# Transformer block with adaptive normalisation, attention, convolution and routed experts

A Trainium2 kernel in Tile, and a series of changes to it. Each change is traced through the code, then its result is given.

The kernel processes 256 tokens of width 1024 through adaptive normalisation, attention and convolution branches with gates, an output projection, and a 32-expert layer done in eight rounds (`NQ = NE // 4`) of four experts each. `pump` sends weight blocks from `stream` in list order into slots taken from `free`; `slot` finds a block through `where`, and `release` returns its slot and pumps again. The tensor engine accumulates in eight PSUM banks named `B[0]` to `B[7]`, the vector and scalar engines evacuate them, and small generator tasks are stepped at most once per unit by `run_units`. The code fixes the issue order under `tc.manual_schedule()`, while the framework derives the waits from the tiles each instruction reads and writes. In the expert part `dispatch`, `up`, `down` and `combine` run per round, `ga2` scales the expert output, and `ACC` collects the result.

## The inputs

The reference program's inputs, by name, type and shape:

~~~text
x: float32 [1, 256, 1024]
c: float32 [1, 1024]
w_ada: float32 [1, 1024, 6144]
b_ada: float32 [1, 6144]
g_norm1: float32 [1, 1024]
g_norm2: float32 [1, 1024]
w_in: float32 [1, 1024, 5120]
g_q: float32 [1, 64]
g_k: float32 [1, 64]
conv_w: float32 [1, 3, 512]
conv_b: float32 [1, 512]
w_pa: float32 [1, 512, 1024]
w_pb: float32 [1, 512, 1024]
w_o: float32 [1, 1024, 1024]
w_rg: float32 [1, 1024, 4]
b_rg: float32 [1, 4]
w_re: float32 [1, 1024, 32]
b_re: float32 [1, 32]
w1: float32 [1, 32, 1024, 512]
w3: float32 [1, 32, 1024, 512]
w2: float32 [1, 32, 512, 1024]
~~~

## The kernel

This version passes the check below. Parts that the changes do not touch are left out, as marked.

~~~python
from contextlib import ExitStack
import numpy as np
import concourse.bass as bass
import concourse.tile as tile
from concourse import mybir
from concourse._compat import with_exitstack
F32 = mybir.dt.float32
FR = mybir.dt.float32r
BF = mybir.dt.bfloat16
I32 = mybir.dt.int32
U32 = mybir.dt.uint32
AF = mybir.ActivationFunctionType
OP = mybir.AluOpType
AX = mybir.AxisListType
T = 256
D = 1024
DK = D // 128
NH = 8
HD = 64
RH = 8
NE = 32
NG = 4
EG = 8
DE = 512
CAP = 32
NQ = NE // 4
Q_OVER = 2
EPS = 1e-6
NEG = -1.0e30
OFF = -1000.0
RING = 12
ST = 4
FIRST = ("sc0 sh0 qk0 sc1 qk1 sh1 qk2 sc2 qk3 sh2 qk4 sc3 qk5 sh3 qk6 qk7").split()
@with_exitstack
def block_kernel(ctx, tc, A, out):
    nc = tc.nc
    PE, V, S, G, SY = nc.tensor, nc.vector, nc.scalar, nc.gpsimd, nc.sync
    const = ctx.enter_context(tc.tile_pool(name="const", bufs=1))
    ring = ctx.enter_context(tc.tile_pool(name="ring", bufs=1))
    psum = ctx.enter_context(tc.tile_pool(name="psum", bufs=1, space=bass.MemoryType.PSUM))
    ctx.enter_context(tc.manual_schedule())
    def dram(name, off, ap):
        t = A[name]
        return bass.AP(tensor=t.tensor, offset=t.offset + off, ap=ap)
    PS = [psum.tile([128, 512], F32, name=f"ps{i}") for i in range(8)]
    slots = [ring.tile([128, 4, 512], F32, name=f"slot{i}") for i in range(RING)]
    free = list(range(RING))
    lent = {}
    where = {}
    stream = []
    sent = [0]
    def cols256(s):
        return s.rearrange("p a n -> p (a n)").rearrange("p (k n) -> p k n", k=8)
    def cols128(s):
        return s.rearrange("p a (b n) -> p (a b) n", n=128)
    def pump(limit=None):
        while sent[0] < (limit or len(stream)):
            n = sent[0]
            fit = [i for i in free if i in lent and n <= lent[i]] or [i for i in free if i not in lent]
            if not fit:
                return
            free.remove(fit[0])
            key, src = stream[n]
            where[key] = fit[0]
            d = slots[fit[0]]
            if key.startswith("qkv"):
                d = d[:, :3, :]
            elif key[:4] in ("sc1.", "sh1."):
                d = cols256(d)
            elif key.startswith("last"):
                d = cols128(d)
            SY.dma_start(d, src)
            sent[0] += 1
    def slot(key):
        assert key in where, key
        return slots[where[key]]
    def release(key):
        free.append(where.pop(key))
        pump()
    def ada_piece(i):
        for h in range(2):
            stream.append((f"ada{i}.{h}", dram("w_ada", 512 * i + 512 * h * 6 * D,
                                               [[6 * D, 128], [128 * 6 * D, 4], [1, 512]])))
    def in_piece(i, halves=(0, 1)):
        for h in halves:
            stream.append((f"in{i}.{h}", dram("w_in", 512 * i + 512 * h * 5 * D,
                                              [[5 * D, 128], [128 * 5 * D, 4], [1, 512]])))
    SH1, SC1, GA1, SH2, SC2, GA2 = 0, 2, 4, 6, 8, 10
    SPREAD = (GA1, GA1 + 1)
    QI, KI, VI, XBI, BGI, CGI, GI = 0, 1, 2, 3, 4, 5, 6
    for nm in FIRST:
        i = int(nm[2:])
        if nm[0] == "q":
            stream.append((f"qkv.{i}", dram("w_in", i * 128 * 5 * D, [[5 * D, 128], [512, 3], [1, 512]])))
        else:
            stream.append((f"{nm[:2]}1.{i}", dram("w_ada", 512 * (SC1 if nm[:2] == "sc" else SH1) + 256 * i,
                                                  [[6 * D, 128], [128 * 6 * D, 8], [1, 256]])))
    for piece, i in ((in_piece, CGI), (ada_piece, GA1), (in_piece, XBI), (ada_piece, GA1 + 1), (in_piece, BGI),
                     (ada_piece, SC2), (in_piece, GI), (ada_piece, SC2 + 1), (in_piece, GI + 1), (ada_piece, SH2),
                     (in_piece, GI + 2), (ada_piece, SH2 + 1), (in_piece, GI + 3)):
# ... lines 101 to 105 left out
    for nm in ("w_pa", "w_pb"):
        for h in range(2):
            stream.append((f"{nm}.{h}", dram(nm, 512 * h, [[D, 128], [128 * D, 4], [1, 512]])))
    for n in range(2):
        for h in range(2):
            stream.append((f"wo{n}.{h}", dram("w_o", 512 * n + 512 * h * D, [[D, 128], [128 * D, 4], [1, 512]])))
    for q in range(NQ):
        for k in range(DK):
            for nm in ("w1", "w3"):
                stream.append((f"{nm}.{q}.{k}", dram(nm, 4 * q * D * DE + k * 128 * DE,
                                                     [[DE, 128], [D * DE, 4], [1, DE]])))
        if q == 0:
            ada_piece(GA2)
            ada_piece(GA2 + 1)
        for n in range(2 if q < NQ - 1 else 1):
            for k in range(4):
                stream.append((f"w2.{q}.{k}.{n}", dram("w2", 4 * q * DE * D + k * 128 * D + 512 * n,
                                                       [[D, 128], [DE * D, 4], [1, 512]])))
    for c in range(4):
        stream.append((f"last.{c}", dram("w2", 4 * (NQ - 1) * DE * D + 512 + 128 * c,
                                         [[D, 128], [128 * D, 16], [1, 128]])))
    mid_cm = tc.tile_pool(name="mid", bufs=1, side="right")
    mid = mid_cm.__enter__()
    h1_cm = tc.tile_pool(name="h1", bufs=1, side="right")
    hbuf = [p.tile([128, 2, 4, T], FR, name=f"hbuf{i}") for i, p in enumerate((mid, h1_cm.__enter__()))]
    ybT = [hbuf[1][:, i] for i in range(2)]
    def hpart(lo, k):
        return hbuf[k // 4][:, lo, k % 4, :]
    st_hi = [mid.tile([128, 512], FR, name=f"sthi{i}") for i in range(ST)]
    st_lo = [mid.tile([128, 512], FR, name=f"stlo{i}") for i in range(ST)]
    yaT = [mid.tile([128, 4, T], FR, name=f"yaT{i}") for i in range(2)]
    mgT = [[yaT[i], hbuf[0][:, i]] for i in range(2)]
    gate_cm = tc.tile_pool(name="gate", bufs=1, side="right")
    gp = gate_cm.__enter__()
    gates = [gp.tile([128, DK, T], F32, name=f"gates{i}") for i in range(2)]
    hf = gates[0]
    sq = gp.tile([128, 2, 512], F32, name="sq")
# ... lines 143 to 147 left out
    front_cm = tc.tile_pool(name="front", bufs=1)
    front = front_cm.__enter__()
    qkb = front.tile([128, 2048], F32, name="qkb")
    qk = [qkb[:, 1024 * i:1024 * i + 1024].rearrange("p (t n) -> p t n", t=2) for i in range(2)]
    vt = front.tile([128, 2, 512], F32, name="vt")
    qkTb = front.tile([128, 2048], F32, name="qkTb")
    qkT = [qkTb[:, 1024 * i:1024 * i + 1024].rearrange("p (a t) -> p a t", a=4) for i in range(2)]
    PT = [qkTb[:, :1536], qkb[:, :1536]]
    misc = front.tile([128, 1536], F32, name="misc")
    cgT = misc[:, :1024].rearrange("p (a t) -> p a t", a=4)
    def flat(ap):
        return ap.rearrange("p a b -> p (a b)")
    jp = qkb[:, 256:384].bitcast(I32)
    G.iota(jp, pattern=[[1, 128]], base=0, channel_multiplier=-1)
    ident = const.tile([128, 128], F32, name="ident")
    V.tensor_scalar(ident, jp, 0.0, None, op0=OP.is_equal)
    iota_i = const.tile([128, NE], I32, name="iota_i")
    G.iota(iota_i, pattern=[[1, NE]], base=0, channel_multiplier=0)
    RC, RT = {}, {}
    for tn, group in (("c", (("c", 8),)), ("a", (("b_ada", 48), ("g_norm1", 8))),
# ... lines 168 to 170 left out
        t = mid.tile([n, 128], F32, name="rows_a") if tn == "a" else qkb[:n, (0 if tn == "b" else 128):][:, :128]
# ... lines 172 to 175 left out
    def load_rows(nm, eng):
        tn, r, n = RC[nm]
        eng.dma_start(RT[tn][0][r:r + n, :], dram(nm, 0, [[128, n], [1, 128]]))
    load_rows("c", SY)
    x = const.tile([128, 2, D], F32, name="x")
    for t in range(2):
        SY.dma_start(x[:, t, :], dram("x", t * 128 * D, [[D, 128], [1, D]]))
    g16 = mid.tile([128, 2, 2, RH], F32, name="g16")
    gcol = const.tile([128, 2], F32, name="gcol")
    rope = mid.tile([128, 2, 2, RH], F32, name="rope")
    rtab = mid.tile([128, 2, 2, 2, 2, RH], F32, name="rtab")
# ... lines 187 to 198 left out
    def small(shape, dt=F32):
        small_n[0] += 1
        return small_pool[0].tile(shape, dt, name=f"sm{small_n[0]}")
    def columns(tn, bank):
        t, n, _ = RT[tn]
        cols = const.tile([128, n], F32, name="cols_" + tn)
        PE.transpose(bank[:, :n], t, ident[:n, :n])
        V.tensor_copy(cols, bank[:, :n])
        RT[tn][2] = cols
    def col(nm, i=0, n=8):
        tn, r, _ = RC[nm]
        return RT[tn][2][:, r + i:r + i + n]
    def warm(n, bank=PS[5]):
        for _ in range(n):
            PE.matmul(bank[:, :128], ident, ident, start=True, stop=True)
    one = const.tile([128, 1], F32, name="one")
# ... lines 215 to 222 left out
    sel = const.tile([128, 1], F32, name="sel")
# ... lines 224 to 226 left out
    ga1 = mid.tile([128, D], F32, name="ga1")
    wr = mid.tile([128, DK, 36], F32, name="wr")
    br = mid.tile([128, 36], F32, name="br")
    def router_loads():
        G.dma_start(wr[:, :, :NG], dram("w_rg", 0, [[NG, 128], [128 * NG, DK], [1, NG]]))
        G.dma_start(wr[:, :, NG:], dram("w_re", 0, [[NE, 128], [128 * NE, DK], [1, NE]]))
        G.memset(br, 0.0)
        G.dma_start(br[0:1, :NG], dram("b_rg", 0, [[NG, 1], [1, NG]]))
        G.dma_start(br[0:1, NG:], dram("b_re", 0, [[NE, 1], [1, NE]]))
        yield 1
    mask = mid.tile([128, 256], F32, name="mask")
    V.memset(mask[:, :128], 0.0)
    V.tensor_scalar(mask[:, 128:], jp, 0.0, NEG, op0=OP.is_gt, op1=OP.mult)
    before = const.tile([128, 128], BF, name="before")
    V.tensor_scalar(before, jp, 0.0, None, op0=OP.is_gt)
    ones = const.tile([128, 128], BF, name="ones")
    V.memset(ones, 1.0)
    iota = const.tile([128, NE], F32, name="iota")
    V.tensor_copy(iota, iota_i)
    iota_o = const.tile([128, NE], F32, name="iota_o")
    V.tensor_scalar(iota_o, iota, OFF, None, op0=OP.add)
    desc = const.tile([128, NG], F32, name="desc")
    V.tensor_scalar(desc, iota[:, :NG], -1.0, float(NG), op0=OP.mult, op1=OP.add)
    def rsqrt_tail(r, u, ms):
        V.reciprocal(r, r)
        V.scalar_tensor_tensor(u, r, -0.5, r, op0=OP.mult, op1=OP.mult)
        V.tensor_mul(u, u, ms)
        V.scalar_tensor_tensor(r, u, 1.5, r, op0=OP.add, op1=OP.mult)
    part = [mid.tile([128, 512], F32, name=f"part{i}") for i in range(2)]
    part_n = [0]
    def ada_sum(p, w, k, first):
        if first:
            V.tensor_scalar(p, w, sil[:, k:k + 1], None, op0=OP.mult)
        else:
            V.scalar_tensor_tensor(p, w, sil[:, k:k + 1], p, op0=OP.mult, op1=OP.add)
    def ada_bias(i, p):
        G.memset(p, 0.0)
        G.dma_start(p[0:1, :], dram("b_ada", 512 * i, [[512, 1], [1, 512]]))
    def ada_part(i, p):
        for k in range(DK):
            ada_sum(p, slot(f"ada{i}.{k // 4}")[:, k % 4, :], k, k == 0 and i not in SPREAD)
            if k % 4 == 3:
                release(f"ada{i}.{k // 4}")
            yield 1
    def ada_cols(p, bank, n=4):
        for i in range(n):
            PE.matmul(bank[:, i:i + 1], p[:, 128 * i:128 * i + 128], one, start=True, stop=True)
    a1, sh1 = small([128, 8]), small([128, 8])
    a2, sh2 = small([128, 8]), small([128, 8])
    def ada_scale(half, which, bank, a, g):
        hs = slice(4 * half, 4 * half + 4)
        V.tensor_add(a[:, hs], bank[:, :4], col("b_ada", 4 * which + 4 * half, 4))
        V.scalar_tensor_tensor(a[:, hs], a[:, hs], 1.0, col(g, 4 * half, 4), op0=OP.add, op1=OP.mult)
    def ada_shift(half, which, bank, sh):
        hs = slice(4 * half, 4 * half + 4)
        V.tensor_add(sh[:, hs], bank[:, :4], col("b_ada", 4 * which + 4 * half, 4))
    def ada_spread(p, obank, dst):
        PE.matmul(obank, one.to_broadcast([128, 128]), p, start=True, stop=True)
        V.tensor_copy(dst, obank)
    ss, ms, rinv1, nu = small([128, 2]), small([128, 2]), small([128, 2]), small([128, 2])
    V.scalar_tensor_tensor(hf[:, :4, :], x[:, 0, :], 1.0, x[:, 0, :], op0=OP.mult, op1=OP.mult,
                           accum_out=ss[:, 0:1])
    S.activation(hf[:, 4:, :], x[:, 1, :], AF.Square, accum_out=ss[:, 1:2])
    V.tensor_scalar(ms, ss, 1.0 / D, EPS, op0=OP.mult, op1=OP.add)
    S.activation(rinv1, ms, AF.Sqrt)
    rsqrt_tail(rinv1, nu, ms)
    xh = [flat(sq), flat(vt)]
    V.tensor_scalar(xh[0], x[:, 0, :], rinv1[:, 0:1], None, op0=OP.mult)
    S.activation(xh[1], x[:, 1, :], AF.Copy, scale=rinv1[:, 1:2])
    def x_transposes(t):
        for k in range(DK):
            PE.transpose(PS[k // 2][:, 256 * (k % 2) + 128 * t:256 * (k % 2) + 128 * t + 128],
                         xh[t][:, 128 * k:128 * k + 128], ident)
    def x_copies():
        for b in range(4):
            d = flat(hf[:, 2 * b:2 * b + 2, :])
            if b % 2:
                S.activation(d, PS[b], AF.Copy)
            else:
                V.tensor_copy(d, PS[b])
# ... lines 307 to 310 left out
    def parts_of(i, shape):
        hi, lo = st_hi[i % ST], st_lo[i % ST]
        if len(shape) == 3:
            hi, lo = (b.rearrange("p (a b) -> p a b", a=shape[1]) for b in (hi, lo))
        return hi, lo
    def split_next():
        i = split_n[0]
        split_n[0] += 1
        key, view, last, _ = units[i]
        src = view(slot(key))
        hi, lo = parts_of(i, src.shape)
        S.activation(hi, src, AF.Copy)
        (G if i in on_pool else V).tensor_sub(lo, src, hi.bitcast(F32))
        if last:
            release(key)
    def run_units(n):
        for i in range(done[0], n):
            while split_n[0] < min(i + ST, len(units)):
                split_next()
            _, view, _, pe = units[i]
            pe(*parts_of(i, view(slots[0]).shape))
            for g in starts.get(i, ()):
                tasks.append([g(), 0])
            for t in list(tasks):
                if t[1] > 0:
                    t[1] -= 1
                    continue
                try:
                    t[1] = (next(t[0]) or 1) - 1
                except StopIteration:
                    tasks.remove(t)
        done[0] = n
    def after(i, g):
        starts.setdefault(i, []).append(g)
    def mm3(o, xhi, xlo, whi, wlo, w_stationary, start, stop):
        if w_stationary:
            pr = [(whi, xhi), (whi, xlo), (wlo, xhi)]
        else:
            pr = [(xhi, whi), (xhi, wlo), (xlo, whi)]
        for n, (l, r) in enumerate(pr):
            PE.matmul(o, l, r, start=start and n == 0, stop=stop and n == 2, skip_group_check=True)
    def wo_unit(n, k, banks):
        def part_t(t, k, hi, lo):
            ts = slice(128 * t, 128 * t + 128)
            ah, al = (mgT[i][k // 4][:, k % 4, :] for i in range(2))
            mm3(banks[t], ah[:, ts], al[:, ts], hi, lo, False, k == 0, k == DK - 1)
        def pe(hi, lo):
            part_t(0, k, hi, lo)
            if n == 0 or k < 4:
                part_t(1, k, hi, lo)
                return
            held.append((k, hi, lo))
            if k == DK - 1:
                resid(1, 0)
                squares(1, 0)
                for h in held:
                    part_t(1, *h)
                transp(1, 0)
        units.append((f"wo{n}.{k // 4}", lambda s: s[:, k % 4, :], k % 4 == 3, pe))
    held = []
    def qkv_unit(k, n, banks):
        def pe(hi, lo):
            for t in range(2):
                ts = slice(128 * t, 128 * t + 128)
                mm3(banks[t], hpart(0, k)[:, ts], hpart(1, k)[:, ts], hi, lo, False, k == 0, k == DK - 1)
        units.append((f"qkv.{k}", lambda s: s[:, n, :], n == 2, pe))
    def feat_unit(key, k, banks):
        def pe(hi, lo):
            for j in range(4):
                o = banks[j // 2][:, 256 * (j % 2):256 * (j % 2) + 256]
                js = slice(128 * j, 128 * j + 128)
                mm3(o, hpart(0, k), hpart(1, k), hi[:, js], lo[:, js], True,
                    k == 0 and j % 2 == 0, k == DK - 1 and j % 2 == 1)
        units.append((f"{key}.{k // 4}", lambda s: s[:, k % 4, :], k % 4 == 3, pe))
    def pa_unit(key, j, bank, y):
        def pe(hi, lo):
            for k in range(4):
                mm3(bank[:, 256 * (j % 2):256 * (j % 2) + 256], y[0][:, k, :], y[1][:, k, :], hi[:, k, :], lo[:, k, :],
                    True, k == 0, k == 3)
        units.append((f"{key}.{j // 4}", lambda s: s[:, :, 128 * (j % 4):128 * (j % 4) + 128], j % 4 == 3, pe))
    B = PS
# ... lines 392 to 394 left out
    U_CG, U_XB, U_BG, U_G = 24, 32, 40, 48
# ... lines 396 to 399 left out
    U_PA = len(units)
# ... lines 401 to 404 left out
    U_WO = len(units)
    wob = ((4, 5), (2, 3))
    for n in range(2):
        for k in range(DK):
            wo_unit(n, k, [B[b] for b in wob[n]])
    def first_cols(i, shift, bank, p, w):
        for c in range(2):
            PE.matmul(bank[:, c:c + 1], p[:, 128 * c:128 * c + 128], w, start=True, stop=True)
        cs = slice(2 * i, 2 * i + 2)
        if shift:
            V.tensor_add(sh1[:, cs], bank[:, :2], col("b_ada", 4 * SH1 + 2 * i, 2))
        else:
            V.tensor_add(a1[:, cs], bank[:, :2], col("b_ada", 4 * SC1 + 2 * i, 2))
            V.scalar_tensor_tensor(a1[:, cs], a1[:, cs], 1.0, col("g_norm1", 2 * i, 2), op0=OP.add, op1=OP.mult)
    def first_ada(i, shift, bank):
        key = f"{('sc', 'sh')[shift]}1.{i}"
        w = cols256(slot(key))
        for kk in range(2):
            for j in range(4):
                k = 2 * j + kk
                PE.matmul(bank[32 * j:32 * j + 32, :256], sil[:, k:k + 1].to_broadcast([128, 32]), w[:, k, :],
                          start=kk == 0, stop=kk == 1)
        release(key)
        p = part[shift][:, :256]
        if shift and not i:
            V.tensor_copy(p, bank[:, :256])
        else:
            S.activation(p, bank[:, :256], AF.Copy)
        yield 1
        first_cols(i, shift, bank, p, sel)
    def modulate1(k):
        S.activation(hpart(0, k), hf[:, k, :], AF.Identity, bias=sh1[:, k:k + 1], scale=a1[:, k:k + 1])
        V.tensor_scalar(hf[:, k, :], hf[:, k, :], a1[:, k:k + 1], sh1[:, k:k + 1], op0=OP.mult, op1=OP.add)
        V.tensor_sub(hpart(1, k), hf[:, k, :], hpart(0, k).bitcast(F32))
    def first_scale(i):
        if i == 1:
            yield from first_ada(i, 0, B[6])
            return
        p = misc[:, 256 * i:256 * i + 256]
        w = cols256(slot(f"sc1.{i}"))
        for k in range(DK):
            ada_sum(p, w[:, k, :], k, k == 0)
            if k % 2:
                yield 1
        release(f"sc1.{i}")
        first_cols(i, 0, B[6], p, one)
    def first_shift(i):
        yield from first_ada(i, 1, B[7])
        for k in (2 * i, 2 * i + 1):
            modulate1(k)
            yield 1
# ... lines 456 to 458 left out
    ruq = small([128, 4 * NH])
    sqs = [sq, misc[:, :1024].rearrange("p (t n) -> p t n", t=2)]
    rt = [misc[:, 1024 + 128 * i:1152 + 128 * i].rearrange("p (n h i) -> p n h i", n=2, h=NH) for i in range(4)]
    def small_work():
        columns("b", B[7])
# ... lines 464 to 510 left out
    def v_task():
        for t in range(2):
            S.activation(vt[:, t, :], B[4 + t], AF.Copy)
            yield 1
    u = cgT
    yv = flat(sq).rearrange("p (c t) -> p c t", c=4)
    def cg_task():
        for b in range(2):
            S.activation(flat(cgT[:, 2 * b:2 * b + 2, :]), B[6 + b], AF.Copy)
            yield 1
    def u_task():
        for b in range(2):
            d = flat(u[:, 2 * b:2 * b + 2, :])
            V.tensor_mul(d, d, B[b])
            yield 1
        for j in range(4):
            S.activation(yv[:, j, :], u[:, j, :], AF.Identity, bias=col("conv_b", j, 1),
                         scale=col("conv_w", 8 + j, 1))
            yield 1
            for s in (1, 2):
                V.scalar_tensor_tensor(yv[:, j, s:], u[:, j, :T - s], col("conv_w", 4 * (2 - s) + j, 1),
                                       yv[:, j, s:], op0=OP.mult, op1=OP.add)
    def yb_task():
        for b in range(2):
            d = flat(yv[:, 2 * b:2 * b + 2, :])
            V.tensor_mul(d, d, B[6 + b])
            yield 1
    def yb_split():
        for i in range(2):
            d = ybT[0][:, 2 * i:2 * i + 2, :]
            S.activation(d, yv[:, 2 * i:2 * i + 2, :], AF.Copy)
            V.tensor_sub(ybT[1][:, 2 * i:2 * i + 2, :], yv[:, 2 * i:2 * i + 2, :], d.bitcast(F32))
            yield 1
# ... lines 544 to 585 left out
    def scores():
        for h in range(4):
            for f, w in ((0, 128), (1, 256)):
                for b in range(2):
                    o = 64 * b
                    qh, kh = qkT[0][o:o + 64, h, :], qkT[1][o:o + 64, h, :]
                    b0, b1, b2 = (B[i] for i in score_banks[b])
                    d = (b1, b2)[h // 2][:, 256 * (h % 2):256 * (h % 2) + 256] if f else b0[:, 128 * h:128 * h + 128]
                    PE.matmul(d, qh[:, 128 * f:128 * f + 128], kh[:, :w], start=True, stop=True)
    def values():
        for h in range(4):
            for f in range(2):
                for b in range(2):
                    hh = 2 * h + b
                    y = B[4 + h // 2][64 * b:64 * b + 64, 256 * (h % 2) + 128 * f:256 * (h % 2) + 256]
                    p = PT[b][:, 1024 + 128 * h:1152 + 128 * h] if f else PT[b][:, 256 * h:256 * h + 256]
                    PE.matmul(y, vt[:, f, 64 * hh:64 * hh + 64], p, start=f == 0, stop=f == 1)
    def ya_out():
        for i in range(2):
            d = flat(yaT[0][:, 2 * i:2 * i + 2, :])
            S.activation(d, B[4 + i], AF.Copy)
            V.tensor_sub(flat(yaT[1][:, 2 * i:2 * i + 2, :]), B[4 + i], d.bitcast(F32))
# ... lines 608 to 624 left out
    def gate_task(i):
        assert i >= 2 or RING not in where.values()
        assert i < 2 or RING + 1 not in where.values()
        for b in range(2):
            k = 4 * (i % 2) + 2 * b
            S.activation(flat(gates[i // 2][:, k:k + 2, :]), B[gate_banks[i][b]], AF.Sigmoid)
            yield 1
    def pa_task(c, n):
        g = flat(gates[n][:, 2 * c:2 * c + 2, :])
        V.tensor_mul(g, g, B[pab[c][n]])
        if n:
            g0 = flat(gates[0][:, 2 * c:2 * c + 2, :])
            G.tensor_add(g0, g0, g)
            yield 3
            k = 2 * c % 4
            mh, ml = (mgT[i][c // 2][:, k:k + 2, :] for i in range(2))
            S.activation(flat(mh), g0, AF.Copy)
            V.tensor_sub(flat(ml), g0, flat(mh).bitcast(F32))
        yield 1
    def gate1_task(half, bank, wait):
        p = part[half]
        yield from ada_part(GA1 + half, p)
        yield wait
        ada_spread(p, bank, ga1[:, 512 * half:512 * half + 512])
    def mod2_task(half, shift, bank, wait):
        p = part[half]
        yield from ada_part((SH2 if shift else SC2) + half, p)
        yield wait
        ada_cols(p, bank)
        if shift:
            ada_shift(half, SH2, bank, sh2)
        else:
            ada_scale(half, SC2, bank, a2, "g_norm2")
    wr2 = const.tile([128, DK, 36], F32, name="wr2")
    bias = const.tile([128, 36], F32, name="bias")
    def router_task(bank):
        V.tensor_mul(wr2, wr, a2[:, :, None].to_broadcast([128, DK, 36]))
        for k in range(DK):
            V.scalar_tensor_tensor(bias, wr[:, k, :], sh2[:, k:k + 1], br if k == 0 else bias, op0=OP.mult, op1=OP.add)
        yield 3
        PE.matmul(B[bank][:, :36], one.to_broadcast([128, 128]), bias, start=True, stop=True)
        V.tensor_copy(bias, B[bank][:, :36])
        yield 1
    ss2 = small([128, 2, 2])
    L = B[6]
    def resid(n, t):
        cs = slice(512 * n, 512 * n + 512)
        V.tensor_mul(sl, B[wob[n][t]], ga1[:, cs])
        V.tensor_add(x[:, t, cs], x[:, t, cs], sl)
    def squares(n, t):
        cs = slice(512 * n, 512 * n + 512)
        S.activation(B[wob[n][t]], x[:, t, cs], AF.Square, accum_out=ss2[:, t, n:n + 1])
    def transp(n, t):
        bank = B[wob[n][t]]
        for k in range(4):
            PE.transpose(bank[:, 128 * k:128 * k + 128],
                         x[:, t, 512 * n + 128 * k:512 * n + 128 * k + 128], ident)
        if t == 0:
            S.activation(flat(xT[:, t]), bank, AF.Copy)
        else:
            V.tensor_copy(flat(xT[:, t]), bank)
    def logits(n, t):
        for k in range(4 * n, 4 * n + 4):
            PE.matmul(L[:, 64 * t:64 * t + 36], xT[:, t, k % 4, :], wr2[:, k, :],
                      start=k == 0 and t == 0, stop=k == 7 and t == 1, skip_group_check=True)
    def resid_task(n):
        for t in range(2):
            resid(n, t)
            yield 1
        for t in range(2):
            squares(n, t)
            transp(n, t)
            yield 1
        for t in range(2):
            logits(n, t)
# ... lines 700 to 704 left out
    after(21, qk_task)
    for half in range(2):
        after(20, lambda half=half: iter([ada_bias(GA1 + half, part[half])]))
    after(23, v_task)
    after(31, cg_task)
    after(39, u_task)
    after(42, attention)
    after(47, yb_task)
    after(31, lambda: gate1_task(0, B[6], 10))
    after(39, lambda: gate1_task(1, B[7], 4))
    for i, (n, bank, wait) in enumerate(((50, 2, 2), (57, 6, 2), (62, 7, 1), (68, 2, 2))):
        after(n, lambda i=i, bank=bank, wait=wait: mod2_task(i % 2, i // 2, B[bank], wait))
    for i in range(4):
        after(U_G + 8 * i + 7, lambda i=i: gate_task(i))
    after(U_PA - 1, yb_split)
    for c in range(4):
# ... lines 721 to 724 left out
    def more_slots(pool, n):
        for _ in range(n):
            free.append(len(slots))
            slots.append(pool.tile([128, 4, 512], F32, name=f"slot{len(slots)}"))
        pump()
# ... lines 730 to 736 left out
    next(b)
    warm(4)
    next(b, 0)
    for k in range(2):
        split_next()
        modulate1(k)
    run_units(19)
    free.append(RING)
    pump()
    run_units(U_G + 21)
    front_cm.__exit__(None, None, None)
    late = ctx.enter_context(tc.tile_pool(name="late", bufs=1, reuse_waits="tile"))
    more_slots(late, 3)
    run_units(U_WO + 3)
    gate_cm.__exit__(None, None, None)
    h1_cm.__exit__(None, None, None)
# ... lines 753 to 755 left out
    late2 = ctx.enter_context(tc.tile_pool(name="late2", bufs=1, reuse_waits="tile"))
    xg = late2.tile([128, DK, 128], F32, name="xg")
    xT = xg.rearrange("p (t k) n -> p t k n", t=2)
    sl = late2.tile([128, DE], F32, name="sl")
    hidT = sl.rearrange("p (k n) -> p k n", k=4)
    more_slots(late2, 3)
    run_units(len(units) - 3)
    S.activation(tables[:, 1:2], one, AF.Sqrt)
    run_units(len(units))
    assert not tasks
    mid_cm.__exit__(None, None, None)
    late3 = ctx.enter_context(tc.tile_pool(name="late3", bufs=1, side="right", reuse_waits="tile"))
    more_slots(late3, 4)
    ysb = late3.tile([128, 512], F32, name="ysb")
    GW = late3.tile([128, 3, 2, 128], F32, name="GW")
    Gt, Wt, WT = (GW[:, i] for i in range(3))
    ga2 = late3.tile([128, D], F32, name="ga2")
    small_pool[0] = late3
    S.dma_start(ga2[0:1, :], dram("b_ada", 512 * GA2, [[D, 1], [1, D]]))
    def ga2_part(half, h):
        key = f"ada{GA2 + half}.{h}"
        for kk in range(2):
            for j in (2 * h, 2 * h + 1):
                k = 2 * j + kk
                PE.matmul(B[half][32 * j:32 * j + 32, :], sil[:, k:k + 1].to_broadcast([128, 32]),
                          slot(key)[:, k % 4, :], start=kk == 0, stop=kk == 1, skip_group_check=True)
        release(key)
    resid(1, 1)
    ga2_part(0, 0)
    logits(1, 0)
    squares(1, 1)
    transp(1, 1)
    ga2_part(0, 1)
    S.activation(ysb, B[0], AF.Copy)
    logits(1, 1)
    ga2_part(1, 0)
    warm(8, B[4])
    ms2, rinv2, nu2 = small([128, 2]), small([128, 2]), small([128, 2])
    V.tensor_add(ms2, ss2[:, :, 0], ss2[:, :, 1])
    V.tensor_scalar(ms2, ms2, 1.0 / D, EPS, op0=OP.mult, op1=OP.add)
    S.activation(rinv2, ms2, AF.Sqrt)
    rsqrt_tail(rinv2, nu2, ms2)
    lg, gm, fm = small([128, 2, 36]), small([128, 2]), small([128, 2])
# ... lines 799 to 822 left out
    R = B[3]
# ... lines 824 to 834 left out
    def weights():
        V.tensor_sub(dv, v8[:, :, 1], v8[:, :, 0])
        V.tensor_sub(gs, lg[:, :, :NG], gm[:, :, None].to_broadcast([128, 2, NG]))
        S.activation(e1, dv, AF.Exp)
        S.activation(gs, gs, AF.Exp)
        V.tensor_reduce(gsum, gs, axis=AX.X, op=OP.add)
        V.tensor_scalar(dv, e1, 1.0, None, op0=OP.add)
        V.tensor_mul(dv, dv, gsum)
        V.reciprocal(dv, dv)
        V.tensor_mul(e1, e1, dv)
        V.tensor_mul(wc, oh[:, :, 0, :], dv[:, :, None].to_broadcast([128, 2, NE]))
        V.tensor_mul(oh[:, :, 1, :], oh[:, :, 1, :], e1[:, :, None].to_broadcast([128, 2, NE]))
        V.tensor_add(wc, wc, oh[:, :, 1, :])
    ACC = [[B[0], B[1]], [B[2], B[3]]]
    HA, HB, YC, YD = B[4], B[5], B[6], B[7]
    def onehots(q):
        w4 = Wt.rearrange("p t (e c) -> p t e c", e=4)
        V.tensor_tensor(w4, rp[:, :, 4 * q:4 * q + 4, None].to_broadcast([128, 2, 4, CAP]),
                        iota_o[:, None, None, :].to_broadcast([128, 2, 4, CAP]), op=OP.is_equal)
        V.tensor_mul(Gt, Wt, rinv2[:, :, None].to_broadcast([128, 2, 128]))
    def onehot_w(q):
        w4 = Wt.rearrange("p t (e c) -> p t e c", e=4)
        V.tensor_mul(w4, w4, wc[:, :, 4 * q:4 * q + 4, None].to_broadcast([128, 2, 4, CAP]))
    def dispatch(q, banks=(HA, HB)):
        for h in range(2):
            o = banks[h]
            for k in range(4 * h, 4 * h + 4):
                for t in range(2):
                    PE.matmul(o[:, 128 * (k % 4):128 * (k % 4) + 128], x[:, t, 128 * k:128 * k + 128],
                              Gt[:, t, :], start=t == 0, stop=t == 1)
            for k in range(4 * h, 4 * h + 4):
                src = o[:, 128 * (k % 4):128 * (k % 4) + 128]
                if h:
                    S.activation(xg[:, k, :], src, AF.Identity, bias=sh2[:, k:k + 1], scale=a2[:, k:k + 1])
                else:
                    V.tensor_scalar(xg[:, k, :], src, a2[:, k:k + 1], sh2[:, k:k + 1], op0=OP.mult, op1=OP.add)
    def weights_T(q):
        for t in range(2):
            PE.transpose(YC[:, 128 * t:128 * t + 128], Wt[:, t, :], ident)
        S.activation(WT.rearrange("p t n -> p (t n)"), YC[:, :256], AF.Copy)
    def up(q):
        for k in range(DK):
            for nm, o in (("w1", HA), ("w3", HB)):
                w = slot(f"{nm}.{q}.{k}")
                for j in range(4):
                    js = slice(32 * j, 32 * j + 32)
                    PE.matmul(o[js, :], xg[:, k, js], w[:, j, :], start=k == 0, stop=k == DK - 1)
                release(f"{nm}.{q}.{k}")
            if q == 0 and k == 0:
                ga2_part(1, 1)
            if q == 0 and k == 1:
                weights()
                onehot_w(0)
            if k == 4:
                weights_T(q)
        S.activation(sl, HA, AF.Silu)
        V.tensor_mul(sl, sl, HB)
        for i in range(4):
            PE.transpose(YD[:, 128 * i:128 * i + 128], sl[:, 128 * i:128 * i + 128], ident)
        S.activation(flat(hidT), YD, AF.Copy)
    def down(q, n, k):
        w = slot(f"w2.{q}.{k}.{n}")
        for j in range(4):
            js = slice(32 * j, 32 * j + 32)
            PE.matmul((YC, YD)[n][js, :], hidT[:, k, js], w[:, j, :], start=k == 0, stop=k == 3)
        release(f"w2.{q}.{k}.{n}")
    def down_last(c):
        w = cols128(slot(f"last.{c}"))
        cs = slice(128 * c, 128 * c + 128)
        for k in range(4):
            for j in range(4):
                js = slice(32 * j, 32 * j + 32)
                PE.matmul((YD, YC)[c % 2][js, cs], hidT[:, k, js], w[:, 4 * j + k, :], start=k == 0, stop=k == 3)
        release(f"last.{c}")
    def combine(q, n, c0=0, cn=512, bank=None):
        cs, ns = slice(c0, c0 + cn), slice(512 * n + c0, 512 * n + c0 + cn)
        V.tensor_mul(ysb[:, cs], (bank or (YC, YD)[n])[:, cs], ga2[:, ns])
        for t in range(2):
            PE.matmul(ACC[t][n][:, cs], WT[:, t, :], ysb[:, cs], start=q == 0, stop=q == NQ - 1, skip_group_check=True)
    def store(n, c0=0, cn=512):
        for t in range(2):
            o, a = x[:, t, 512 * n + c0:512 * n + c0 + cn], ACC[t][n][:, c0:c0 + cn]
            if t:
                S.activation(o, a, AF.Copy)
            else:
                V.tensor_copy(o, a)
        S.dma_start(bass.AP(tensor=out.tensor, offset=out.offset + 512 * n + c0,
                            ap=[[D, 128], [128 * D, 2], [1, cn]]), x[:, :, 512 * n + c0:512 * n + c0 + cn])
    wo = small([128, 2, NE])
    cnt, cnt_i = small([128, 1 + NE]), small([128, 1 + NE], I32)
    ecnt, wcol = small([128, 1]), small([128, 2])
    def count():
        V.scalar_tensor_tensor(wo, rp, OFF + CAP, wc, op0=OP.is_ge, op1=OP.mult)
        for t in range(2):
            PE.matmul(YD[:, :NE], ones, ohs[:, t, :], start=t == 0, stop=t == 1)
        V.tensor_copy(cnt[:, 1:], YD[:, :NE])
        V.tensor_reduce(cnt[:, 0:1], cnt[:, 1:], axis=AX.X, op=OP.max)
        V.tensor_copy(cnt_i, cnt)
    def overflow(q):
        yw = GW[:, :2].rearrange("p a t n -> p (a t n)")
        n_max = nc.values_load(cnt_i[0:1, 0:1], min_val=0, max_val=T)
        with tc.If(n_max > CAP):
            V.memset(ecnt, 0.0)
            with tc.For_i(0, NE, 1) as e:
                n_e = nc.values_load(cnt_i[0:1, bass.ds(e + 1, 1)], min_val=0, max_val=T)
                with tc.If(n_e > CAP):
                    for t in range(2):
                        V.scalar_tensor_tensor(WT[:, 0, :NE], iota, ecnt, wo[:, t, :], op0=OP.is_equal, op1=OP.mult,
                                               accum_out=wcol[:, t:t + 1])
                    for t in range(2):
                        V.tensor_scalar(Gt[:, t, :], ident, rinv2[:, t:t + 1], None, op0=OP.mult)
                        for h, o in enumerate((YC, YD)):
                            for k in range(4):
                                PE.matmul(o[:, 128 * k:128 * k + 128], x[:, t, 512 * h + 128 * k:512 * h + 128 * k + 128],
                                          Gt[:, t, :], start=True, stop=True)
                            for k in range(4 * h, 4 * h + 4):
                                V.tensor_scalar(xg[:, k, :], o[:, 128 * (k % 4):128 * (k % 4) + 128], a2[:, k:k + 1],
                                                sh2[:, k:k + 1], op0=OP.mult, op1=OP.add)
                        for nm, o in (("w1", HA), ("w3", HB)):
                            for k in range(DK):
                                SY.dma_start(ysb, A[nm][0, bass.ds(e, 1), 128 * k:128 * k + 128, :].rearrange(
                                    "e p n -> p (e n)"))
                                PE.matmul(o, xg[:, k, :], ysb, start=k == 0, stop=k == DK - 1)
                        S.activation(sl, HA, AF.Silu)
                        V.tensor_mul(sl, sl, HB)
                        for k in range(4):
                            PE.transpose(YC[:, 128 * k:128 * k + 128], sl[:, 128 * k:128 * k + 128], ident)
                        S.activation(flat(hidT), YC, AF.Copy)
                        for n in range(2):
                            ns = slice(512 * n, 512 * n + 512)
                            for k in range(4):
                                SY.dma_start(ysb, A["w2"][0, bass.ds(e, 1), 128 * k:128 * k + 128, ns].rearrange(
                                    "e p n -> p (e n)"))
                                PE.matmul(YD, hidT[:, k, :], ysb, start=k == 0, stop=k == 3)
                            V.scalar_tensor_tensor(yw, YD, wcol[:, t:t + 1], ga2[:, ns], op0=OP.mult, op1=OP.mult)
                            PE.matmul(ACC[t][n], ident, yw, start=False, stop=False, skip_group_check=True)
                V.tensor_scalar(ecnt, ecnt, 1.0, None, op0=OP.add)
            onehots(q)
            onehot_w(q)
            dispatch(q)
    onehots(0)
    dispatch(0, (YC, YD))
    for q in range(NQ):
        up(q)
        if q == 0:
            p = [ysb, flat(xg)[:, :512]]
            S.activation(p[1], B[1], AF.Copy)
            for half in range(2):
                g = ga2[:, 512 * half:512 * half + 512]
                PE.matmul((HA, HB)[half], sel.to_broadcast([128, 128]), p[half], start=True, stop=False)
                PE.matmul((HA, HB)[half], one[0:1, :].to_broadcast([1, 128]), g[0:1, :], start=False, stop=True)
                V.tensor_copy(g, (HA, HB)[half])
        down(q, 0, 0)
        if q + 1 < NQ:
            onehots(q + 1)
            onehot_w(q + 1)
            dispatch(q + 1)
        for k in range(1, 4):
            down(q, 0, k)
        combine(q, 0)
        if q == NQ - 1:
            store(0)
            down_last(0)
            for c in range(4):
                if c < 2:
                    down_last(c + 1)
                combine(q, 1, 128 * c, 128, (YD, YC)[c % 2])
                store(1, 128 * c, 128)
                if c == 2:
                    down_last(3)
            break
        for k in range(4):
            down(q, 1, k)
        combine(q, 1)
        if q == Q_OVER - 1:
            count()
            for t in range(2):
                for n in range(2):
                    PE.matmul(ACC[t][n], ident, x[:, t, 512 * n:512 * n + 512], start=False, stop=False,
                              skip_group_check=True)
        if q == Q_OVER:
            overflow(q + 1)
_INS = ["x", "c", "w_ada", "b_ada", "g_norm1", "g_norm2", "w_in", "g_q", "g_k", "conv_w", "conv_b",
        "w_pa", "w_pb", "w_o", "w_rg", "b_rg", "w_re", "b_re", "w1", "w3", "w2"]
def _rope_table():
    f = np.float32
    inv = f(500000.0) ** (-np.arange(0, 2 * RH, 2, dtype=f) / f(2 * RH))
    ang = np.arange(T, dtype=f)[:, None] * inv[None, :]
    return np.ascontiguousarray(np.stack([np.cos(ang), np.sin(ang)], axis=1).astype(f))
def kernel(**inputs):
    import concourse.bacc as _bacc
    from concourse.bass_utils import run_bass_kernel_spmd as _run
    nc = _bacc.Bacc("TRN2", target_bir_lowering=False, num_devices=1)
    arrays, aps = {}, {}
    for name in _INS + ["rope"]:
        a = _rope_table() if name == "rope" else np.ascontiguousarray(inputs[name])
        arrays[f"in_{name}_dram"] = a
        aps[name] = nc.dram_tensor(f"in_{name}_dram", a.shape, mybir.dt.from_np(a.dtype), kind="ExternalInput").ap()
    out = nc.dram_tensor("out_0_dram", (1, T, D), F32, kind="ExternalOutput").ap()
# ... lines 1034 to 1038 left out
~~~

## The check

Each version is built for the chip and then run in the instruction-level simulator with its race detector on. The run must end, and the outputs must be finite and agree with the reference within bounds. A version can fail by a data race (a PSUM bank conflict among them), a semaphore race, a deadlock, NaN or inf, wrong values, a read of memory that it has not written, or a refusal by the build. The simulator fills memory that was never written with NaN and refuses most reads of bytes that still belong to an earlier tile. Tile gives a tile its slot at its first write; tiles of one tag take their slots in the order in which the code first writes them, while other ready work may be reordered; a deadlock over slots is found when the kernel is built.

## Change 1, to the kernel above

This one passes the check and is taken as given; some later changes start from it.

~~~diff
--- before.py
+++ after.py
@@ -51,8 +51,6 @@
     sent = [0]
     def cols256(s):
         return s.rearrange("p a n -> p (a n)").rearrange("p (k n) -> p k n", k=8)
-    def cols128(s):
-        return s.rearrange("p a (b n) -> p (a b) n", n=128)
     def pump(limit=None):
         while sent[0] < (limit or len(stream)):
             n = sent[0]
@@ -67,8 +65,6 @@
                 d = d[:, :3, :]
             elif key[:4] in ("sc1.", "sh1."):
                 d = cols256(d)
-            elif key.startswith("last"):
-                d = cols128(d)
             SY.dma_start(d, src)
             sent[0] += 1
     def slot(key):
@@ -117,7 +113,7 @@
         if q == 0:
             ada_piece(GA2)
             ada_piece(GA2 + 1)
-        for n in range(2 if q < NQ - 1 else 1):
+        for n in range(2):
             for k in range(4):
                 stream.append((f"w2.{q}.{k}.{n}", dram("w2", 4 * q * DE * D + k * 128 * D + 512 * n,
                                                        [[D, 128], [DE * D, 4], [1, 512]])))
@@ -437,17 +433,7 @@
         V.tensor_scalar(hf[:, k, :], hf[:, k, :], a1[:, k:k + 1], sh1[:, k:k + 1], op0=OP.mult, op1=OP.add)
         V.tensor_sub(hpart(1, k), hf[:, k, :], hpart(0, k).bitcast(F32))
     def first_scale(i):
-        if i == 1:
-            yield from first_ada(i, 0, B[6])
-            return
-        p = misc[:, 256 * i:256 * i + 256]
-        w = cols256(slot(f"sc1.{i}"))
-        for k in range(DK):
-            ada_sum(p, w[:, k, :], k, k == 0)
-            if k % 2:
-                yield 1
-        release(f"sc1.{i}")
-        first_cols(i, 0, B[6], p, one)
+        yield from first_ada(i, 0, B[6])
     def first_shift(i):
         yield from first_ada(i, 1, B[7])
         for k in (2 * i, 2 * i + 1):
@@ -712,7 +698,7 @@
     after(47, yb_task)
     after(31, lambda: gate1_task(0, B[6], 10))
     after(39, lambda: gate1_task(1, B[7], 4))
-    for i, (n, bank, wait) in enumerate(((50, 2, 2), (57, 6, 2), (62, 7, 1), (68, 2, 2))):
+    for i, (n, bank, wait) in enumerate(((50, 2, 2), (58, 6, 2), (66, 2, 2), (74, 7, 2))):
         after(n, lambda i=i, bank=bank, wait=wait: mod2_task(i % 2, i // 2, B[bank], wait))
     for i in range(4):
         after(U_G + 8 * i + 7, lambda i=i: gate_task(i))
@@ -898,28 +884,11 @@
             js = slice(32 * j, 32 * j + 32)
             PE.matmul((YC, YD)[n][js, :], hidT[:, k, js], w[:, j, :], start=k == 0, stop=k == 3)
         release(f"w2.{q}.{k}.{n}")
-    def down_last(c):
-        w = cols128(slot(f"last.{c}"))
-        cs = slice(128 * c, 128 * c + 128)
-        for k in range(4):
-            for j in range(4):
-                js = slice(32 * j, 32 * j + 32)
-                PE.matmul((YD, YC)[c % 2][js, cs], hidT[:, k, js], w[:, 4 * j + k, :], start=k == 0, stop=k == 3)
-        release(f"last.{c}")
-    def combine(q, n, c0=0, cn=512, bank=None):
-        cs, ns = slice(c0, c0 + cn), slice(512 * n + c0, 512 * n + c0 + cn)
-        V.tensor_mul(ysb[:, cs], (bank or (YC, YD)[n])[:, cs], ga2[:, ns])
+    def combine(q, n):
+        ns = slice(512 * n, 512 * n + 512)
+        V.tensor_mul(ysb, (YC, YD)[n], ga2[:, ns])
         for t in range(2):
-            PE.matmul(ACC[t][n][:, cs], WT[:, t, :], ysb[:, cs], start=q == 0, stop=q == NQ - 1, skip_group_check=True)
-    def store(n, c0=0, cn=512):
-        for t in range(2):
-            o, a = x[:, t, 512 * n + c0:512 * n + c0 + cn], ACC[t][n][:, c0:c0 + cn]
-            if t:
-                S.activation(o, a, AF.Copy)
-            else:
-                V.tensor_copy(o, a)
-        S.dma_start(bass.AP(tensor=out.tensor, offset=out.offset + 512 * n + c0,
-                            ap=[[D, 128], [128 * D, 2], [1, cn]]), x[:, :, 512 * n + c0:512 * n + c0 + cn])
+            PE.matmul(ACC[t][n], WT[:, t, :], ysb, start=q == 0, stop=q == NQ - 1, skip_group_check=True)
     wo = small([128, 2, NE])
     cnt, cnt_i = small([128, 1 + NE]), small([128, 1 + NE], I32)
     ecnt, wcol = small([128, 1]), small([128, 2])
@@ -992,17 +961,6 @@
         for k in range(1, 4):
             down(q, 0, k)
         combine(q, 0)
-        if q == NQ - 1:
-            store(0)
-            down_last(0)
-            for c in range(4):
-                if c < 2:
-                    down_last(c + 1)
-                combine(q, 1, 128 * c, 128, (YD, YC)[c % 2])
-                store(1, 128 * c, 128)
-                if c == 2:
-                    down_last(3)
-            break
         for k in range(4):
             down(q, 1, k)
         combine(q, 1)
@@ -1014,6 +972,15 @@
                               skip_group_check=True)
         if q == Q_OVER:
             overflow(q + 1)
+    for n in range(2):
+        for t in range(2):
+            o = x[:, t, 512 * n:512 * n + 512]
+            if t:
+                S.activation(o, ACC[t][n], AF.Copy)
+            else:
+                V.tensor_copy(o, ACC[t][n])
+            (SY, S)[t].dma_start(bass.AP(tensor=out.tensor, offset=out.offset + t * 128 * D + 512 * n,
+                                         ap=[[D, 128], [1, 512]]), o)
 _INS = ["x", "c", "w_ada", "b_ada", "g_norm1", "g_norm2", "w_in", "g_q", "g_k", "conv_w", "conv_b",
         "w_pa", "w_pb", "w_o", "w_rg", "b_rg", "w_re", "b_re", "w1", "w3", "w2"]
 def _rope_table():
~~~

## Change 2, on top of change 1

~~~diff
--- before.py
+++ after.py
@@ -51,6 +51,8 @@
     sent = [0]
     def cols256(s):
         return s.rearrange("p a n -> p (a n)").rearrange("p (k n) -> p k n", k=8)
+    def cols128(s):
+        return s.rearrange("p a (b n) -> p (a b) n", n=128)
     def pump(limit=None):
         while sent[0] < (limit or len(stream)):
             n = sent[0]
@@ -117,9 +119,6 @@
             for k in range(4):
                 stream.append((f"w2.{q}.{k}.{n}", dram("w2", 4 * q * DE * D + k * 128 * D + 512 * n,
                                                        [[D, 128], [DE * D, 4], [1, 512]])))
-    for c in range(4):
-        stream.append((f"last.{c}", dram("w2", 4 * (NQ - 1) * DE * D + 512 + 128 * c,
-                                         [[D, 128], [128 * D, 16], [1, 128]])))
     mid_cm = tc.tile_pool(name="mid", bufs=1, side="right")
     mid = mid_cm.__enter__()
     h1_cm = tc.tile_pool(name="h1", bufs=1, side="right")
@@ -276,8 +275,8 @@
     def ada_shift(half, which, bank, sh):
         hs = slice(4 * half, 4 * half + 4)
         V.tensor_add(sh[:, hs], bank[:, :4], col("b_ada", 4 * which + 4 * half, 4))
-    def ada_spread(p, obank, dst):
-        PE.matmul(obank, one.to_broadcast([128, 128]), p, start=True, stop=True)
+    def ada_spread(p, obank, dst, w):
+        PE.matmul(obank, w.to_broadcast([128, 128]), p, start=True, stop=True)
         V.tensor_copy(dst, obank)
     ss, ms, rinv1, nu = small([128, 2]), small([128, 2]), small([128, 2]), small([128, 2])
     V.scalar_tensor_tensor(hf[:, :4, :], x[:, 0, :], 1.0, x[:, 0, :], op0=OP.mult, op1=OP.mult,
@@ -631,7 +630,7 @@
         p = part[half]
         yield from ada_part(GA1 + half, p)
         yield wait
-        ada_spread(p, bank, ga1[:, 512 * half:512 * half + 512])
+        ada_spread(p, bank, ga1[:, 512 * half:512 * half + 512], one)
     def mod2_task(half, shift, bank, wait):
         p = part[half]
         yield from ada_part((SH2 if shift else SC2) + half, p)
@@ -764,8 +763,11 @@
             for j in (2 * h, 2 * h + 1):
                 k = 2 * j + kk
                 PE.matmul(B[half][32 * j:32 * j + 32, :], sil[:, k:k + 1].to_broadcast([128, 32]),
-                          slot(key)[:, k % 4, :], start=kk == 0, stop=kk == 1, skip_group_check=True)
+                          slot(key)[:, k % 4, :], start=kk == 0, stop=kk == 1 and j > 0, skip_group_check=True)
         release(key)
+        if h == 0:
+            PE.matmul(B[half][:32, :], one[0:1, :].to_broadcast([1, 32]), ga2[0:1, 512 * half:512 * half + 512],
+                      start=False, stop=True, skip_group_check=True)
     resid(1, 1)
     ga2_part(0, 0)
     logits(1, 0)
@@ -949,10 +951,7 @@
             p = [ysb, flat(xg)[:, :512]]
             S.activation(p[1], B[1], AF.Copy)
             for half in range(2):
-                g = ga2[:, 512 * half:512 * half + 512]
-                PE.matmul((HA, HB)[half], sel.to_broadcast([128, 128]), p[half], start=True, stop=False)
-                PE.matmul((HA, HB)[half], one[0:1, :].to_broadcast([1, 128]), g[0:1, :], start=False, stop=True)
-                V.tensor_copy(g, (HA, HB)[half])
+                ada_spread(p[half], (HA, HB)[half], ga2[:, 512 * half:512 * half + 512], sel)
         down(q, 0, 0)
         if q + 1 < NQ:
             onehots(q + 1)
~~~

This change drops the `last` entries from `stream`, adds the `b_ada` row inside `ga2_part` by a one-row matmul, and spreads `ga2` through `ada_spread` with a weight argument. Two things are to be checked: whether the row accumulates in `B[half][:32]` so that the `sel` sum counts it once, and whether every key still looked up by `slot` remains in `stream`.

`S.dma_start(ga2[0:1, :], ...)` puts the row in partition 0 of `ga2`; the printed write over it is the copy in `ada_spread`, after `up(0)`. In `ga2_part(half, 0)` the j=0 group fills partitions 0 to 31 of `B[half]`, start on kk=0. The new matmul has K=1 and `start=False`, so it adds the row to those same 32 partitions. The starts for j=1, 2 and 3 write other quadrants, and the Trainium skill's PSUM page limits a first matmul's clearing to the quadrants it writes. All 32 rows of a group are alike, so `sel` counts the row exactly as often as it counts group 0's partial sum: once. The separate `one[0:1, :]` matmul after `up(0)` is gone, so no second addition follows.

The `w2` loop, with `for n in range(2)`, appends 8·2·4 = 64 keys, and `down` looks up eight per round, 64 in all. `ga2_part` looks up the four `ada10` and `ada11` keys, still appended at q=0. `down_last`, the reader of the `last` keys, is absent from the version it starts from.

Verdict: it passes the check.

Result: the version passed the check.

## Change 3, on top of change 1

~~~diff
--- before.py
+++ after.py
@@ -117,9 +117,6 @@
             for k in range(4):
                 stream.append((f"w2.{q}.{k}.{n}", dram("w2", 4 * q * DE * D + k * 128 * D + 512 * n,
                                                        [[D, 128], [DE * D, 4], [1, 512]])))
-    for c in range(4):
-        stream.append((f"last.{c}", dram("w2", 4 * (NQ - 1) * DE * D + 512 + 128 * c,
-                                         [[D, 128], [128 * D, 16], [1, 128]])))
     mid_cm = tc.tile_pool(name="mid", bufs=1, side="right")
     mid = mid_cm.__enter__()
     h1_cm = tc.tile_pool(name="h1", bufs=1, side="right")
~~~

This change removes from `stream` the four `last` entries, which load the second column half of the final round's `w2` in 128-column pieces. Two things are to be checked: whether the `w2.{q}.{k}.{n}` entries alone supply every block that `down` reads, and whether `pump` and the slot bookkeeping in `free`, `lent` and `where` stay consistent with the shorter `stream`.

In the version it starts from, `for n in range(2)` appends `w2.{q}.{k}.{n}` for eight q, two n and four k: 64 entries. Each round calls `down(q, 0, k)` and `down(q, 1, k)` for k = 0 to 3, eight lookups, 64 in total. Entry `w2.7.k.1` starts at `4 * 7 * DE * D + k * 128 * D + 512` and takes four experts of 512 columns. Over four k that is 16 blocks of 128 rows, columns 512 to 1023, the same data the `last` pieces held. `down_last`, which looked those pieces up, is already gone.

`pump` sends `stream[n]` with `n = sent[0]`, strictly in list order, and the four entries stood at the end. Every remaining entry keeps its index, so the test `n <= lent[i]` and the slot chosen are the same for it. Earlier the four took slots from `free` and left keys in `where` that no `release` popped; now those slots stay in `free`. Once `sent[0]` equals `len(stream)`, the loop in `pump` ends, and `release` still returns each slot once.

Verdict: it passes the check.

Result: the version passed the check.

## Change 4, on top of change 2

~~~diff
--- before.py
+++ after.py
@@ -51,8 +51,6 @@
     sent = [0]
     def cols256(s):
         return s.rearrange("p a n -> p (a n)").rearrange("p (k n) -> p k n", k=8)
-    def cols128(s):
-        return s.rearrange("p a (b n) -> p (a b) n", n=128)
     def pump(limit=None):
         while sent[0] < (limit or len(stream)):
             n = sent[0]
@@ -951,7 +949,10 @@
             p = [ysb, flat(xg)[:, :512]]
             S.activation(p[1], B[1], AF.Copy)
             for half in range(2):
-                ada_spread(p[half], (HA, HB)[half], ga2[:, 512 * half:512 * half + 512], sel)
+                g = ga2[:, 512 * half:512 * half + 512]
+                PE.matmul((HA, HB)[half], sel.to_broadcast([128, 128]), p[half], start=True, stop=False)
+                PE.matmul((HA, HB)[half], one[0:1, :].to_broadcast([1, 128]), g[0:1, :], start=False, stop=True)
+                V.tensor_copy(g, (HA, HB)[half])
         down(q, 0, 0)
         if q + 1 < NQ:
             onehots(q + 1)
~~~

This change deletes the helper `cols128` and, after `up(0)`, replaces the `ada_spread` call with a `sel` matmul, a one-row matmul of `g[0:1, :]` and a copy into `ga2`. Two things are to be checked: whether no remaining line uses `cols128`, and whether the `b_ada` row enters each half of `ga2` exactly once across `ga2_part` and this block.

The version it starts from has no `last` entries in `stream`, no branch for them in `pump` and no `down_last`. The last two were the places that called `cols128`; the `sc1.` and `sh1.` keys use `cols256`. Deleting the helper therefore leaves nothing unresolved.

In `ga2_part(half, 0)` a matmul with `start=False` adds `ga2[0:1, 512 * half:512 * half + 512]` to all 32 partitions of `B[half][:32]`. Those rows travel into `p[half]`: `ysb` for half 0, `flat(xg)[:, :512]` for half 1. The matmul with `sel` counts each group of 32 once, so after it `(HA, HB)[half]` already holds the product sum plus one `b_ada` row.

The next matmul multiplies `one[0:1, :]`, spread to 128 columns, by `g[0:1, :]` with `start=False`. Partition 0 of `g` still holds the loaded row, because `V.tensor_copy(g, (HA, HB)[half])` comes afterwards and half 0's copy touches only columns 0 to 511. All 128 partitions gain a second row. `ga2` is the product sum plus twice `b_ada`, and every `combine` scales the expert output by it.

Verdict: it gives wrong values.

Result: the version gave wrong values.

~~~text
output 0 (1, 256, 1024): relative error 6.380e-02 (under 2e-2 is asked for); farthest at (0, 124, 544): 618.6661376953125 for 508.7856750488281
~~~

## Change 5, on top of change 1

~~~diff
--- before.py
+++ after.py
@@ -82,7 +82,7 @@
             stream.append((f"in{i}.{h}", dram("w_in", 512 * i + 512 * h * 5 * D,
                                               [[5 * D, 128], [128 * 5 * D, 4], [1, 512]])))
     SH1, SC1, GA1, SH2, SC2, GA2 = 0, 2, 4, 6, 8, 10
-    SPREAD = (GA1, GA1 + 1)
+    SPREAD = (GA1, GA1 + 1, GA2, GA2 + 1)
     QI, KI, VI, XBI, BGI, CGI, GI = 0, 1, 2, 3, 4, 5, 6
     for nm in FIRST:
         i = int(nm[2:])
@@ -665,7 +665,7 @@
         for k in range(4):
             PE.transpose(bank[:, 128 * k:128 * k + 128],
                          x[:, t, 512 * n + 128 * k:512 * n + 128 * k + 128], ident)
-        if t == 0:
+        if t == n:
             S.activation(flat(xT[:, t]), bank, AF.Copy)
         else:
             V.tensor_copy(flat(xT[:, t]), bank)
@@ -729,7 +729,7 @@
     run_units(19)
     free.append(RING)
     pump()
-    run_units(U_G + 21)
+    run_units(U_G + 27)
     front_cm.__exit__(None, None, None)
     late = ctx.enter_context(tc.tile_pool(name="late", bufs=1, reuse_waits="tile"))
     more_slots(late, 3)
@@ -745,8 +745,6 @@
     sl = late2.tile([128, DE], F32, name="sl")
     hidT = sl.rearrange("p (k n) -> p k n", k=4)
     more_slots(late2, 3)
-    run_units(len(units) - 3)
-    S.activation(tables[:, 1:2], one, AF.Sqrt)
     run_units(len(units))
     assert not tasks
     mid_cm.__exit__(None, None, None)
@@ -757,25 +755,13 @@
     Gt, Wt, WT = (GW[:, i] for i in range(3))
     ga2 = late3.tile([128, D], F32, name="ga2")
     small_pool[0] = late3
-    S.dma_start(ga2[0:1, :], dram("b_ada", 512 * GA2, [[D, 1], [1, D]]))
-    def ga2_part(half, h):
-        key = f"ada{GA2 + half}.{h}"
-        for kk in range(2):
-            for j in (2 * h, 2 * h + 1):
-                k = 2 * j + kk
-                PE.matmul(B[half][32 * j:32 * j + 32, :], sil[:, k:k + 1].to_broadcast([128, 32]),
-                          slot(key)[:, k % 4, :], start=kk == 0, stop=kk == 1, skip_group_check=True)
-        release(key)
+    for half in range(2):
+        ada_bias(GA2 + half, ga2[:, 512 * half:512 * half + 512])
     resid(1, 1)
-    ga2_part(0, 0)
-    logits(1, 0)
     squares(1, 1)
     transp(1, 1)
-    ga2_part(0, 1)
-    S.activation(ysb, B[0], AF.Copy)
     logits(1, 1)
-    ga2_part(1, 0)
-    warm(8, B[4])
+    warm(14, B[4])
     ms2, rinv2, nu2 = small([128, 2]), small([128, 2]), small([128, 2])
     V.tensor_add(ms2, ss2[:, :, 0], ss2[:, :, 1])
     V.tensor_scalar(ms2, ms2, 1.0 / D, EPS, op0=OP.mult, op1=OP.add)
@@ -841,9 +827,9 @@
     def onehot_w(q):
         w4 = Wt.rearrange("p t (e c) -> p t e c", e=4)
         V.tensor_mul(w4, w4, wc[:, :, 4 * q:4 * q + 4, None].to_broadcast([128, 2, 4, CAP]))
-    def dispatch(q, banks=(HA, HB)):
+    def dispatch(q):
         for h in range(2):
-            o = banks[h]
+            o = (HA, HB)[h]
             for k in range(4 * h, 4 * h + 4):
                 for t in range(2):
                     PE.matmul(o[:, 128 * (k % 4):128 * (k % 4) + 128], x[:, t, 128 * k:128 * k + 128],
@@ -866,8 +852,6 @@
                     js = slice(32 * j, 32 * j + 32)
                     PE.matmul(o[js, :], xg[:, k, js], w[:, j, :], start=k == 0, stop=k == DK - 1)
                 release(f"{nm}.{q}.{k}")
-            if q == 0 and k == 0:
-                ga2_part(1, 1)
             if q == 0 and k == 1:
                 weights()
                 onehot_w(0)
@@ -899,7 +883,7 @@
         V.tensor_copy(cnt[:, 1:], YD[:, :NE])
         V.tensor_reduce(cnt[:, 0:1], cnt[:, 1:], axis=AX.X, op=OP.max)
         V.tensor_copy(cnt_i, cnt)
-    def overflow(q):
+    def overflow():
         yw = GW[:, :2].rearrange("p a t n -> p (a t n)")
         n_max = nc.values_load(cnt_i[0:1, 0:1], min_val=0, max_val=T)
         with tc.If(n_max > CAP):
@@ -938,23 +922,18 @@
                             V.scalar_tensor_tensor(yw, YD, wcol[:, t:t + 1], ga2[:, ns], op0=OP.mult, op1=OP.mult)
                             PE.matmul(ACC[t][n], ident, yw, start=False, stop=False, skip_group_check=True)
                 V.tensor_scalar(ecnt, ecnt, 1.0, None, op0=OP.add)
-            onehots(q)
-            onehot_w(q)
-            dispatch(q)
     onehots(0)
-    dispatch(0, (YC, YD))
+    dispatch(0)
     for q in range(NQ):
         up(q)
         if q == 0:
-            p = [ysb, flat(xg)[:, :512]]
-            S.activation(p[1], B[1], AF.Copy)
             for half in range(2):
-                g = ga2[:, 512 * half:512 * half + 512]
-                PE.matmul((HA, HB)[half], sel.to_broadcast([128, 128]), p[half], start=True, stop=False)
-                PE.matmul((HA, HB)[half], one[0:1, :].to_broadcast([1, 128]), g[0:1, :], start=False, stop=True)
-                V.tensor_copy(g, (HA, HB)[half])
+                p = ga2[:, 512 * half:512 * half + 512]
+                for _ in ada_part(GA2 + half, p):
+                    pass
+                ada_spread(p, HB, p)
         down(q, 0, 0)
-        if q + 1 < NQ:
+        if q + 1 < NQ and q != Q_OVER:
             onehots(q + 1)
             onehot_w(q + 1)
             dispatch(q + 1)
@@ -971,7 +950,10 @@
                     PE.matmul(ACC[t][n], ident, x[:, t, 512 * n:512 * n + 512], start=False, stop=False,
                               skip_group_check=True)
         if q == Q_OVER:
-            overflow(q + 1)
+            overflow()
+            onehots(q + 1)
+            onehot_w(q + 1)
+            dispatch(q + 1)
     for n in range(2):
         for t in range(2):
             o = x[:, t, 512 * n:512 * n + 512]
~~~

This change builds `ga2` with `ada_bias`, `ada_part` and `ada_spread` instead of `ga2_part`, reorders the work around the router, and dispatches round `Q_OVER + 1` = 3 after `overflow`. Two things are to be checked: whether `L` receives all eight `k` products for both `t` before it is read, and whether `xg` and `Wt` hold that round's values when `up` and `weights_T` read them.

`logits(n, t)` adds the products k = 4n to 4n+3 into `L[:, 64 * t:64 * t + 36]`, so each t needs a call with n=0 and one with n=1. For n=1, t=0, the unit in `wo_unit` runs `resid(1, 0)`, `squares(1, 0)` and `transp(1, 0)`, and no `logits`. The version it starts from then calls `logits(1, 0)` after the units. `start` is true only at k=0, t=0, so a further such call would have added k = 4 to 7 twice; the deleted line was the one supplier. The diff adds none. `logits(1, 1)` fills only columns 64 to 99 and sets `stop`. Columns 0 to 35 lack four of eight products, 512 of 1024 features, for tokens 0 to 127.

At `q == Q_OVER` the calls `onehots(3)`, `onehot_w(3)` and `dispatch(3)` follow `overflow()`, which may overwrite `Gt`, `Wt` and `xg`. They rewrite all three before `up(3)`, whose `weights_T(3)` rebuilds `WT`. That place holds, but the first 128 tokens are routed on half their features.

Verdict: it gives wrong values.

Result: the version gave wrong values.

~~~text
output 0 (1, 256, 1024): relative error 7.858e-01 (under 2e-2 is asked for); farthest at (0, 75, 664): -1391.3670654296875 for 851.1544189453125
~~~
